# A change to a kernel

A Trainium2 kernel in Tile. Each change is traced through the code before it is run; then its result is given, and at the end why.

## The inputs

From the reference program:

~~~python
D_MODEL = 1024
BATCH = 1
SEQ = 2048
DEPTH = 1
D_MIX = D_MODEL
DN_WIDTH = D_MIX // 2
DN_HEADS = 4
DN_HEAD_DIM = DN_WIDTH // DN_HEADS
CONV_K = 4
DN_CHUNK = 64
SGU_WIDTH = D_MIX - DN_WIDTH
SGU_GROUPS = 4
SGU_GROUP_DIM = SGU_WIDTH // SGU_GROUPS
SGU_CHUNK = 128
IN_COLS = 4 * DN_WIDTH + 2 * DN_HEADS + 2 * SGU_WIDTH
MOE_GROUPS = 8
EXPERTS_PER_GROUP = 8
N_EXPERTS = MOE_GROUPS * EXPERTS_PER_GROUP
TOP_K = 2
D_EXPERT = D_MODEL // 2
MOE_BLOCK = 128
DEEPNORM_ALPHA = (2.0 * DEPTH) ** 0.25
DEEPNORM_BETA = (8.0 * DEPTH) ** -0.25
LN_EPS = 1e-5
RMS_EPS = 1e-6
kernel_name = "hybrid_deltanet_sgu_hmoe_deepnorm"
_first_inputs = setup_inputs
_narrow_inputs = setup_inputs
~~~

The reference program's inputs, by name, type and shape:

~~~text
x: float32 [1, 2048, 1024]
w_in: float32 [1, 1024, 3080]
conv_w: float32 [1, 4, 1536]
a_log: float32 [1, 4]
dt_bias: float32 [1, 4]
dn_norm_w: float32 [1, 128]
sgu_ln_g: float32 [1, 512]
sgu_ln_b: float32 [1, 512]
w_spatial: float32 [1, 4, 128, 128]
b_spatial: float32 [1, 4, 128]
w_out: float32 [1, 1024, 1024]
ln1_g: float32 [1, 1024]
ln1_b: float32 [1, 1024]
w_router_group: float32 [1, 1024, 8]
b_router_group: float32 [1, 8]
w_router_expert: float32 [1, 1024, 64]
b_router_expert: float32 [1, 64]
w_gate: float32 [1, 64, 1024, 512]
w_up: float32 [1, 64, 1024, 512]
w_down: float32 [1, 64, 512, 1024]
ln2_g: float32 [1, 1024]
ln2_b: float32 [1, 1024]
~~~

## The kernel

This version passes the check below. Parts that the changes do not touch are left out, as marked.

~~~python
import math
from contextlib import ExitStack
import numpy as np
import concourse.bass as bass
import concourse.tile as tile
from concourse import mybir
from concourse.masks import make_identity
F32 = mybir.dt.float32
FR = mybir.dt.float32r
BF = mybir.dt.bfloat16
I32 = mybir.dt.int32
U32 = mybir.dt.uint32
# ... lines 13 to 15 left out
PSUM = bass.MemoryType.PSUM
P = 128
D = 1024
S = 2048
NT = S // P
CH = 512
NCH = S // CH
TPC = CH // P
H = 4
KD = D // P
NE = 64
# ... lines 27 to 30 left out
NF = 4
NBIG = 5
RUN = (NE - NF - NBIG) // NBIG
BLOCKS = NF + NBIG * (RUN + 2)
# ... lines 35 to 41 left out
class Threads:
# ... lines 43 to 45 left out
    def add(self, gen, prio, delay=0):
        s = [prio, self.t + delay, gen, True]
        self.side.append(s)
        self.side.sort(key=lambda x: x[0])
        return s
    def step(self, s):
        r = next(s[2], None)
        if r is None:
            s[3] = False
            self.side.remove(s)
            return
        pe, lat = r
        self.t = max(self.t, s[1]) + pe
        s[1] = self.t + lat
    def ready(self):
        for s in self.side:
# ... lines 62 to 73 stand in the diff
    def finish(self, *streams):
        self.until(lambda: not any(s[3] for s in (streams or self.side)))
    def until(self, cond):
        while not cond():
            s = self.ready()
            if s is None:
                s = min(self.side, key=lambda x: x[1])
            self.step(s)
class K:
    def __init__(self, tc, ins, out, scr):
        self.tc, self.nc, self.i, self.out, self.scr = tc, tc.nc, ins, out, scr
    def split(self, hi, lo, src):
        nc = self.nc
        nc.scalar.activation(hi, src, AF.Copy)
        nc.vector.tensor_tensor(lo, src, hi.bitcast(F32), OP.subtract)
    def mm3(self, out, xh, xl, wh, wl, start, stop):
        nc = self.nc
        nc.tensor.matmul(out, xh, wh, start=start, stop=False)
        nc.tensor.matmul(out, xh, wl, start=False, stop=False)
        nc.tensor.matmul(out, xl, wh, start=False, stop=stop)
    def consts(self, pool):
# ... lines 95 to 101 left out
    def mixer(self, base, keep, moe_load):
        tc, nc, I = self.tc, self.nc, self.i
        ident = self.ident
        hb = [P, H, P]
        CB = 16
        NB = P // CB
# ... lines 108 to 110 left out
        right = ExitStack()
        left = ExitStack()
        def pool(ctx, name, bufs, side, space=None):
            kw = {"space": space} if space is not None else {}
            return ctx.enter_context(tc.tile_pool(name=name, bufs=bufs, side=side, reuse_waits="tile", **kw))
        fp = pool(right, "m_f", 4, "right")
        tp = pool(right, "m_t", 2, "right")
        sp = pool(right, "m_s", 2, "right")
        psall = ExitStack()
        psb = pool(psall, "m_pb", 4, "left", PSUM)
        psd = pool(psall, "m_pd", 4, "left", PSUM)
        cp = pool(left, "m_c", 1, "left")
        xp = pool(left, "m_x", 4, "left")
        wp = pool(left, "m_w", 2, "left")
        bp = pool(left, "m_b", 2, "left")
        def prefill():
            if prefills:
                dst, src = prefills.pop()
# ... lines 129 to 131 left out
        def rows(v):
            return bc(v.unsqueeze(2), hb)
        class Feed:
            def __init__(f, wp, pieces, parts, depth=2, ahead=2, width=WP):
                f.parts, f.width = parts, width
                f.wp, f.src, f.raw, f.out, f.depth, f.ahead = wp, list(pieces), [], [], depth, ahead
                f.next_load = f.next_split = f.next_get = 0
                f.limit = len(f.src)
            def load(f):
                while f.next_load < len(f.src) and f.next_load < f.next_split + f.depth:
                    ap, n, width, dst = f.src[f.next_load]
                    r = f.wp.tile([P, f.width], F32, tag="raw", bufs=f.depth, name="wr")
                    rv = r[:, :n * width].rearrange("p (k n) -> p k n", k=n)
                    nc.sync.dma_start(rv, ap)
                    f.raw.append(rv)
                    f.next_load += 1
            def split(f):
                ap, n, width, dst = f.src[f.next_split]
                if dst is None:
                    hi = f.wp.tile([P, f.width], FR, tag="hi", bufs=f.parts, name="whi")[:, :n * width].rearrange("p (k n) -> p k n", k=n)
                    lo = f.wp.tile([P, f.width], FR, tag="lo", bufs=f.parts, name="wlo")[:, :n * width].rearrange("p (k n) -> p k n", k=n)
                else:
                    hi, lo = dst()
                f.load()
                self.split(hi, lo, f.raw.pop(0))
                f.out.append((hi, lo))
                f.next_split += 1
                f.load()
            def get(f):
                f.next_get += 1
                while f.next_split < min(f.limit, f.next_get + f.ahead):
                    f.split()
                return f.out.pop(0)
        GV = [(0, 4), (4, 4)]
        def xtile():
            return (xp.tile([P, 2, CH], FR, tag="xh", name="xh"), xp.tile([P, 2, CH], FR, tag="xl", name="xl"))
        def pieces(c):
            xq = [(I["xT"][c, :, 2 * q:2 * q + 2, :], 2, CH, xtile) for q in range(4)]
            wv = [(I["w_v"][0, :, k:k + n, :], n, 260, None) for k, n in GV]
            pcs = [xq[0], wv[0], xq[1], xq[2], wv[1], xq[3]]
# ... lines 172 to 178 stand in the diff
        feed.split()
        ones = cp.tile([P, P], F32, name="ones")
        nc.vector.memset(ones, 1.0)
        tri = cp.tile([P, P], F32, name="tri")
        nc.gpsimd.affine_select(tri, ones, pattern=[[1, P]], compare_op=OP.is_ge, fill=0.0,
                                base=0, channel_multiplier=-1)
        gts = cp.tile([P, P], F32, name="gts")
        nc.gpsimd.affine_select(gts, ones, pattern=[[-1, P]], compare_op=OP.is_gt, fill=0.0,
                                base=0, channel_multiplier=1)
        convw = cp.tile([P, 12, 4], F32, name="convw")
        nc.sync.dma_start(convw, I["conv_w"])
        alog = cp.tile([P, H], F32, name="alog")
        nc.sync.dma_start(alog, I["a_log"].partition_broadcast(P))
        dtb = cp.tile([P, H], F32, name="dtb")
        nc.sync.dma_start(dtb, I["dt_b"].partition_broadcast(P))
        sgg = cp.tile([P, H], F32, name="sgg")
        nc.sync.dma_start(sgg, I["sgu_g"])
        sgb = cp.tile([P, H], F32, name="sgb")
        nc.sync.dma_start(sgb, I["sgu_b"])
        dnw = cp.tile([P, 1], F32, name="dnw")
        nc.sync.dma_start(dnw, I["dn_w"])
        wsT = cp.tile(hb, F32, name="wsT")
        nc.sync.dma_start(wsT, I["w_sp"])
        cst = cp.tile(hb, F32, name="cst")
        nc.sync.dma_start(cst.rearrange("p g t -> p (g t)"), I["b_sp"].partition_broadcast(P))
# ... lines 204 to 209 left out
        St = [sp.tile(hb, F32, name=f"S{z}", bufs=1) for z in range(2)]
        def setup():
            nc.gpsimd.affine_select(wsT, wsT, pattern=[[0, H], [1, P]], compare_op=OP.is_ge, fill=0.0,
                                    base=0, channel_multiplier=-1)
# ... lines 214 to 217 left out
            for b in (16, 32, 64):
                t = cp.tile([P, P], F32, name=f"blk{b}")
                tv = t.rearrange("p (a c) -> p a c", c=b)
                nc.gpsimd.affine_select(tv, ones.rearrange("p (a c) -> p a c", c=b),
                                        pattern=[[-b, P // b], [0, b]], compare_op=OP.is_ge,
                                        fill=0.0, base=0, channel_multiplier=1)
                nc.gpsimd.affine_select(tv, tv, pattern=[[b, P // b], [0, b]], compare_op=OP.is_ge,
                                        fill=0.0, base=b - 1, channel_multiplier=-1)
# ... lines 226 to 231 left out
            nc.gpsimd.affine_select(id16, bc(ones[:, 0:1].unsqueeze(2), [P, CB, CB]), pattern=[[1, CB], [-1, CB]],
                                    compare_op=OP.is_equal, fill=0.0, base=0, channel_multiplier=0)
            nc.scalar.activation(alog, alog, AF.Exp)
        def setup_cst():
            pr = psd.tile([P, 512], F32, tag="dn", name="prs")
            nc.tensor.matmul(pr, ones, wsT.rearrange("p g t -> p (g t)"), start=True, stop=True)
            for g in range(H):
                nc.vector.scalar_tensor_tensor(cst[:, g, :], pr[:, g * P:(g + 1) * P], sgb[:, g:g + 1], cst[:, g, :],
                                               OP.mult, OP.add)
        prefills = []
        tv = self.scr["tab"].rearrange("(p r) c -> p (r c)", p=P)
        for z in range(2):
            prefills.append((tv[:, z * 2048:(z + 1) * 2048], bc(fill.unsqueeze(1), [P, 4, 512])))
        def four(lhsT, rhs, name):
            p = psd.tile(hb, F32, tag="dn", name=name)
# ... lines 247 to 249 left out
        def tfour(src, name):
            p = psd.tile(hb, F32, tag="dn", name=name)
# ... lines 252 to 262 left out
        def xpiece(o, q):
            while len(o.xh) <= q:
                h, l = o.feed.get()
                o.xh.append(h), o.xl.append(l)
        def tokmajor(o, width, fin):
            ps = [psb.tile([P, 512], F32, tag="big", name="pz") for _ in range(TPC)]
            for k in range(KD):
                xpiece(o, k // 2)
                if k % 4 == 0:
                    hi, lo = o.feed.get()
                for t in range(TPC):
                    ts = slice(t * P, (t + 1) * P)
                    self.mm3(ps[t][:, :width], xsl(o.xh, k, ts), xsl(o.xl, k, ts), hi[:, k % 4, :], lo[:, k % 4, :],
                             k == 0, k == KD - 1)
                    yield 3 * width * 0.42
            for t in range(TPC):
                fin(t, ps[t])
        def chmajor(o, fin, last=False):
            hi, lo = o.feed.get()
            if o.late is not None:
                o.late()
                o.late = None
            ps = psb.tile([P, 512], F32, tag="big", name="pm")
            for k in range(KD):
                self.mm3(ps, hi[:, k, :], lo[:, k, :], xsl(o.xh, k, slice(0, CH)), xsl(o.xl, k, slice(0, CH)),
                         k == 0, k == KD - 1)
                yield 650
                if last and k in (2, 3, 5) and o.feed.next_split < len(o.feed.src):
                    o.feed.split()
            fin(ps)
        def conv(o, m, out):
            def fin(ps):
                pj = bp.tile([P, CH + 3], F32, tag="pj", name="pj")
                nc.gpsimd.tensor_copy(pj[:, :3], carry[:, m, :])
                nc.scalar.activation(pj[:, 3:], ps, AF.Copy)
                nc.scalar.activation(out, ps, AF.Copy, scale=convw[:, m, 3:4])
                nc.gpsimd.tensor_copy(carry[:, m, :], pj[:, CH:])
                for j in range(3):
                    nc.vector.scalar_tensor_tensor(out, pj[:, j:j + CH], convw[:, m, j:j + 1], out, OP.mult, OP.add)
                o.late = lambda: nc.scalar.activation(out, out, AF.Silu)
            return chmajor(o, fin)
        def start(c):
# ... lines 305 to 311 stand in the diff
                done(prev.vp)
            o.ba = sp.tile([P, TPC, 8], F32, tag="ba", name="ba", bufs=1)
            o.vg = [bp.tile([P, 512], F32, tag="kv", name="vg", bufs=5) for _ in range(TPC)]
            def fin0(t, ps):
                nc.vector.tensor_copy(o.ba[:, t, :], ps[:, :8])
                nc.scalar.activation(o.vg[t][:, :252], ps[:, 8:260], AF.Gelu_apprx_tanh)
            def fin1(t, ps):
                nc.scalar.activation(o.vg[t][:, 252:], ps[:, :260], AF.Gelu_apprx_tanh)
            def finu(h):
                return lambda ps: nc.scalar.activation(o.uT[:, h, :], ps, AF.Gelu_apprx_tanh)
# ... lines 322 to 326 left out
            if prev is not None:
# ... lines 328 to 334 left out
        def main_b(o, prev, side, done):
            before = [after(prev.sc)] if prev is not None else []
            ga = side(chain(*before, gates(o)), 2)
            ks = []
            for h in range(H):
                if h == 1:
                    done(o.gt)
                prefill()
                ks.append(bp.tile([P, CH], F32, tag="kv", name="kT", bufs=5))
                yield from conv(o, h, ks[h])
            before = [after(prev.sc)] if prev is not None else []
            kt = side(chain(*before, ktrans(o, ks)), 1, 6000)
            kp = side(chain(after(kt), after(ga), kprep(o)), 1, 6000)
            vs = []
# ... lines 349 to 354 stand in the diff
                yield from conv(o, 4 + h, v)
            o.vp = side(vprep(o, vs), 3, 6000)
            o.mrg = side(chain(after(kp), merge(o)), 1)
# ... lines 358 to 363 stand in the diff
                done(*prev.outs)
            o.zT = fp.tile([P, H, CH], F32, tag="zT", name="zT", bufs=1)
            def finz(h):
                def f(ps):
                    nc.scalar.activation(o.zT[:, h, :], ps, AF.Silu)
                    nc.vector.tensor_scalar(o.zT[:, h, :], o.zT[:, h, :], dnw, None, op0=OP.mult)
                return f
            for h in range(H):
                prefill()
                yield from chmajor(o, finz(h), h == H - 1)
        def gate_norm(o):
            o.mv, o.rs = [], []
            for t in range(TPC):
                mv = sp.tile([P, H, 2], F32, tag="mv", bufs=4, name="mv")
                for g in range(H):
                    st = sp.tile([P, 6], F32, tag="st", name="st")
                    nc.vector.bn_stats(st, o.vg[t][:, g * P:(g + 1) * P])
                    nc.vector.bn_aggr(mv[:, g, :], st)
                rs = sp.tile([P, H], F32, tag="rs", bufs=4, name="rs")
                nc.vector.tensor_scalar(rs, mv[:, :, 1], LN_EPS, None, op0=OP.add)
                self.rpow(rs, rs, H)
                o.mv.append(mv), o.rs.append(rs)
                yield 0, 1500
            for t in range(TPC):
                for g in range(H):
                    gs = slice(g * P, (g + 1) * P)
# ... lines 390 to 392 left out
        def gating(o):
            for t in range(TPC):
# ... lines 395 to 400 left out
                nc.sync.dma_start(self.scr["yT"][o.c, :, 4:8, t * P:(t + 1) * P], yt)
        def gates(o):
            ba = o.ba
            g3 = sp.tile(sh, F32, tag="g3", name="g3", bufs=1)
            ab = sp.tile(sh, F32, tag="gab", name="gab", bufs=1)
            mx = sp.tile(sh, F32, tag="gmx", name="gmx", bufs=1)
            be = sp.tile(sh, F32, tag="be", name="be", bufs=1)
            bsq = o.bsq = sp.tile(sh, F32, tag="bsq", name="bsq", bufs=1)
# ... lines 409 to 421 left out
            pg = psd.tile([P, 512], F32, tag="dn", name="pg")
# ... lines 423 to 425 left out
            o.eg = sp.tile([P, 3, TPC, H], F32, tag="eg", name="eg")
# ... lines 427 to 429 left out
            for t in range(TPC):
                gm = tp.tile(hb, F32, tag="ta", bufs=5, name="gm")
                nc.vector.tensor_tensor(gm, mask(tri), rows(g3[:, t, :]), OP.mult)
                gms.append(gm)
            yield 500, 1500
            for t in range(TPC):
# ... lines 436 to 439 left out
                nc.gpsimd.affine_select(d, d, pattern=[[0, H], [1, P]], compare_op=OP.is_ge, fill=0.0,
                                        base=0, channel_multiplier=-1)
# ... lines 442 to 489 left out
        def merge(o):
# ... lines 491 to 493 left out
            pr = sp.tile([P, CB, CB], F32, tag="pr", name="pr", bufs=1)
# ... lines 495 to 536 left out
            for t in range(0, TPC, 2):
# ... lines 538 to 555 left out
                for z in range(2):
                    T = fp.tile(hb, F32, tag="T", name="T")
# ... lines 558 to 567 left out
        def qprep(o):
# ... lines 569 to 576 left out
            o.rq2 = sp.tile([P, TPC, H], F32, tag="rq2", name="rq2")
            nc.vector.tensor_tensor(o.rq2, rq, rq, OP.mult)
        def attn(o):
            o.at = []
            for t in range(TPC):
                tsl = slice(t * P, (t + 1) * P)
                pa = four(lambda h: o.ktT[t][:, h, :], lambda h: o.qT[h][:, tsl], "pa")
                nc.vector.tensor_tensor(o.dec[t], pa, o.dec[t], OP.mult)
                o.at.append(o.dec[t])
                yield 870, 0
        def scan(o):
            o.outs = []
            SL = 3500
            def out(t, y, ro):
                nc.vector.tensor_tensor(ro, ro, o.rq[:, t, :], OP.mult)
                nc.vector.tensor_tensor(y, y, rows(ro), OP.mult)
# ... lines 593 to 597 left out
                nc.sync.dma_start(self.scr["yT"][o.c, :, 0:4, t * P:(t + 1) * P], yt)
            for t in range(TPC):
                tsl = slice(t * P, (t + 1) * P)
# ... lines 601 to 603 left out
                nc.vector.tensor_tensor(R, pp, rows(o.eg[:, 0, t, :]), OP.mult)
                nc.vector.tensor_tensor(R, o.vb[t], R, OP.subtract)
                po = four(lambda h: o.qT[h][:, tsl], lambda h: S0[:, h, :], "po")
                nc.gpsimd.tensor_tensor(o.kt[t], o.kt[t], rows(o.eg[:, 1, t, :]), OP.mult)
                yield 1740, SL
                y = tp.tile(hb, F32, tag="o", name="o")
                nc.vector.tensor_tensor(y, po, rows(o.eg[:, 0, t, :]), OP.mult)
# ... lines 611 to 620 left out
                ro = sp.tile([P, H], F32, tag="ro", name="ro")
# ... lines 622 to 625 left out
                o.outs.append(run.add(out(t, y, ro), 1, 5000))
                yield 1740, SL
        run = Threads()
# ... lines 629 to 631 left out
        for c in range(NCH):
            if prev is not None:
                prev.sc = run.add(chain(after(prev.mrg), after(prev.qp), attn(prev), scan(prev)), 0)
            run.main(main_a(o, prev, run.add, run.finish))
            run.main(main_b(o, prev, run.add, run.finish))
            prev, o = o, (start(c + 1) if c + 1 < NCH else None)
        run.finish(prev.mrg, prev.qp)
        run.finish()
        while prefills:
            prefill()
        left.close()
        cp2 = pool(base, "o_c", 1, "left")
        yp = pool(base, "o_y", 4, "left")
# ... lines 645 to 650 stand in the diff
        nc.sync.dma_start(b1, I["ln1_b"].partition_broadcast(P))
        wr = cp2.tile([P, KD, 72], F32, name="wr")
        nc.sync.dma_start(wr, I["w_r"])
        br = cp2.tile([P, 72], F32, name="br")
        nc.sync.dma_start(br, I["b_r"].partition_broadcast(P))
        io64 = cp2.tile([P, NE], F32, name="io64")
        nc.gpsimd.iota(io64, pattern=[[1, NE]], base=0, channel_multiplier=0, allow_small_or_imprecise_dtypes=True)
        rec = cp2.tile([P, NT, 2, 4], I32, name="rec")
        nc.gpsimd.iota(rec[:, :, :, 0], pattern=[[P, NT], [0, 2]], base=0, channel_multiplier=1)
        nc.gpsimd.iota(rec[:, :, :, 2], pattern=[[2 * P, NT], [1, 2]], base=0, channel_multiplier=2)
        for j in range(2):
            nc.vector.memset(rec[:, :, j, 3].bitcast(F32), ALPHA if j == 0 else 0.0)
        onesb = cp2.tile([P, P], BF, name="onesb")
        nc.vector.memset(onesb, 1.0)
        lts = cp2.tile([P, P], BF, name="lts")
        nc.gpsimd.affine_select(lts, onesb, pattern=[[1, P]], compare_op=OP.is_gt, fill=0.0,
                                base=0, channel_multiplier=-1)
# ... lines 668 to 691 stand in the diff
            o.xr, o.ln, o.done, yy = [], 0, 0, []
            o.st = sp2.tile([P, TPC, 2, 6], F32, tag="st", name="st2")
            def residual(t):
                rows_of.append((o, t))
                if len(rows_of) > NXR:
                    v, z = rows_of[-1 - NXR]
                    run.until(lambda: v.done > z)
                tt = c * TPC + t0 + t
                o.xr.append(bp2.tile([P, D], F32, tag="xr", bufs=NXR, name="xr"))
                nc.sync.dma_start(o.xr[t], I["x"][tt * P:(tt + 1) * P, :])
            for z in range(0, 2, halves):
                ps = [[psb.tile([P, 512], F32, tag="big", name="po2") for _ in range(halves)] for _ in range(nt)]
# ... lines 704 to 714 stand in the diff
                    for t in range(nt):
# ... lines 716 to 728 stand in the diff
                        nc.vector.scalar_tensor_tensor(o.xr[t][:, zz], o.xr[t][:, zz], ALPHA, ps[t][h], OP.mult, OP.add)
            side(norm(o), 1)
            bc = side(logits(o), 2, 19000)
            o.rt = side(chain(after(bc), *([after(o.before.rt)] if o.before is not None else []), route(o)), 3)
        def norm(o):
            c, t0, nt = o.unit
            mv = sp2.tile([P, TPC, 2], F32, tag="mv", name="mv2")
            rs = sp2.tile([P, 2, TPC], F32, tag="rs", name="rs2")
            for t in range(nt):
                for z in range(2):
                    if z == 1 or nt < TPC:
                        nc.vector.bn_stats(o.st[:, t, z, :], o.xr[t][:, z * 512:(z + 1) * 512])
                nc.vector.bn_aggr(mv[:, t, :], o.st[:, t])
            nc.vector.tensor_scalar(rs[:, 0, :nt], mv[:, :nt, 1], LN_EPS, None, op0=OP.add)
            self.rpow(rs[:, 0, :nt], rs[:, 0, :nt], nt)
            yield 0, 1000
            nc.vector.scalar_tensor_tensor(rs[:, 1, :nt], mv[:, :nt, 0], -1.0, rs[:, 0, :nt], OP.mult, OP.mult)
            for t in range(nt + 1):
                if t < nt:
# ... lines 748 to 754 left out
        def logits(o):
            c, t0, nt = o.unit
            t0 += c * TPC
            o.pl = psd.tile([P, TPC, 72], F32, tag="dn", name="pl")
            for t, xr in enumerate(o.xr):
                while o.ln <= t:
                    yield 0, 500
                hT = bp2.tile([P, KD, P], F32, tag="hT", name="hT")
# ... lines 763 to 766 left out
                nc.sync.dma_start(self.scr["h"][(t0 + t) * P:(t0 + t + 1) * P, :], xr)
                o.done = t + 1
                for k in range(KD):
                    nc.tensor.matmul(o.pl[:, t, :], hT[:, k, :], wr[:, k, :], start=k == 0, stop=k == KD - 1)
                yield 1000, 0
        def route(o):
            c, t0, nt = o.unit
            lg = sp2.tile([P, TPC, 72], F32, tag="lg", name="lg")[:, :nt]
            nc.vector.tensor_tensor(lg, o.pl[:, :nt], bc(br.unsqueeze(1), [P, nt, 72]), OP.add)
# ... lines 776 to 801 stand in the diff
                       allow_small_or_imprecise_dtypes=True)
        nc.gpsimd.iota(code[:, :, RUN:], pattern=[[1, NBIG], [0, 2]], base=1000, channel_multiplier=0,
                       allow_small_or_imprecise_dtypes=True)
        base = cp.tile(per, F32, name="pbase")
        nc.gpsimd.iota(base[:, :, :RUN + 1], pattern=[[0, NBIG], [0, RUN + 1]], base=0, channel_multiplier=NE,
                       allow_small_or_imprecise_dtypes=True)
        nc.gpsimd.iota(base[:, :, RUN + 1:], pattern=[[0, NBIG], [0, 1]], base=P * NE, channel_multiplier=NE,
                       allow_small_or_imprecise_dtypes=True)
        nc.gpsimd.iota(keep["rows"][:, :NF], pattern=[[1, NF]], base=0, channel_multiplier=NE)
        ecol = cp.tile([NE, P], BF, name="ecol")
        nc.gpsimd.iota(ecol, pattern=[[0, P]], base=0, channel_multiplier=1, allow_small_or_imprecise_dtypes=True)
        ep = cp.tile([NE, 1], F32, name="ep")
# ... lines 814 to 819 stand in the diff
        nc.tensor.matmul(pcc, eacc, onesb[:, 0:1], start=True, stop=True)
        key = cp.tile([P, NE], F32, name="pkey")
        nc.vector.scalar_tensor_tensor(key, pc, float(NE), io64, OP.mult, OP.subtract)
        top = cp.tile([P, 8], F32, name="ptop")
        nc.vector.max(top, key[:, NF:])
        kc = cp.tile([NE, 1], F32, name="kc")
        nc.vector.scalar_tensor_tensor(kc, pcc, float(NE), ep, OP.mult, OP.subtract)
        fl = cp.tile([NE, 2], F32, name="fl")
        nc.vector.tensor_scalar(fl[:, 1:2], kc, top[:NE, NBIG - 1:NBIG], None, op0=OP.is_ge)
        nc.vector.tensor_tensor(fl[:, 1:2], fl[:, 1:2], other, OP.mult)
        nc.vector.tensor_tensor(fl[:, 0:1], other, fl[:, 1:2], OP.subtract)
        flb = cp.tile([NE, 2], BF, name="flb")
        nc.vector.tensor_copy(flb, fl)
        pr = psd.tile([NE, 2], F32, tag="dn", name="prk")
        nc.tensor.matmul(pr, lts[:NE, :NE], flb, start=True, stop=True)
        rk = cp.tile([NE, 2], F32, name="rk")
        nc.vector.scalar_tensor_tensor(rk[:, 0:1], pr[:, 0:1], 1.0, fl[:, 0:1], OP.add, OP.mult)
        nc.vector.scalar_tensor_tensor(rk[:, 1:2], pr[:, 1:2], 1001.0, fl[:, 1:2], OP.add, OP.mult)
        cc = cp.tile([NE, 1], F32, name="cc")
        nc.vector.scalar_tensor_tensor(cc, rk[:, 0:1], -1.0, rk[:, 1:2], OP.add, OP.add)
        hit = cp.tile([NE, LB], BF, name="phit")
        flat = "p a b -> p (a b)"
        nc.vector.tensor_scalar(hit, code[:NE].rearrange(flat), cc, None, op0=OP.is_equal)
        pp = psd.tile([P, LB], F32, tag="dn", name="pperm")
        nc.tensor.matmul(pp, ecol, hit, start=True, stop=True)
        nc.vector.tensor_copy(keep["perm"], pp[0:1, :])
        nc.vector.tensor_tensor(keep["rows"][:, NF:], pp, base.rearrange(flat), OP.add)
        nb, ov = cp.tile([P, NE], I32, name="nb"), keep["ov"]
# ... lines 848 to 850 left out
        nc.vector.tensor_scalar(keep["big"], key, top[:, NBIG - 1:NBIG], None, op0=OP.is_ge)
        nc.vector.memset(keep["big"][:, :NF], 0.0)
        nc.vector.tensor_scalar(ov, ov, -1.0, None, op0=OP.add)
        nc.vector.tensor_tensor(ov, ov, keep["big"], OP.subtract)
# ... lines 855 to 857 left out
        nc.vector.tensor_copy(keep["n"], t)
    def route(self, t0, lg, sp, psd, io64, rec, onesb, lts, eacc, scat):
        tc, nc = self.tc, self.nc
        T = lg.shape[1]
        def s3(n, tag, dt=F32):
            return sp.tile([P, TPC, n], dt, tag=tag, name=tag)[:, :T]
# ... lines 864 to 871 left out
        nc.vector.tensor_tensor(oh, bc(io64[:, 0:8].unsqueeze(1), [P, T, 8]), bc(gf, [P, T, 8]), OP.is_equal)
# ... lines 873 to 942 left out
    def phase3(self, ctx, keep, gb):
        tc, nc, I = self.tc, self.nc, self.i
# ... lines 945 to 948 left out
        cp = ctx.enter_context(tc.tile_pool(name="p3c", bufs=1))
        wp = ctx.enter_context(tc.tile_pool(name="p3w", bufs=LEAD + 1))
        tp = ctx.enter_context(tc.tile_pool(name="p3t", bufs=2))
        ps_g = ctx.enter_context(tc.tile_pool(name="p3pg", bufs=4, space=PSUM))
        ps_d = ctx.enter_context(tc.tile_pool(name="p3pd", bufs=2, space=PSUM))
# ... lines 954 to 1008 left out
        def load1(i, k):
            if i < NF:
                return self.load1(i, k)
            r = self.rp.tile([P, D], F32, tag="raw", name="er")
            if i < BLOCKS:
                if k == 0:
                    expert[0] = nc.values_load(keep["perm"][0:1, i - NF:i - NF + 1], engines=[mybir.EngineType.SP],
                                               min_val=0, max_val=NE - 1)
                nc.sync.dma_start(r, I["w_e"][bass.ds(expert[0], 1), :, k, :].rearrange("a p n -> (a p) n"))
            else:
                nc.gpsimd.indirect_dma_start(out=r, out_offset=None, in_=we, in_offset=ioff(lists[0][:, i - BLOCKS, k:k + 1]),
                                             bounds_check=NE * P * 12 - 1, oob_is_err=False)
            return r
# ... lines 1022 to 1024 left out
        def run(lo, hi, ring):
            seg, todo = {}, []
# ... lines 1027 to 1036 left out
            def loads():
# ... lines 1038 to 1041 left out
            def split():
                if queue:
                    i, k = queue.pop(0)
                    hi_, lo_ = wp.tile([P, D], FR, tag="hi", name="ehi"), wp.tile([P, D], FR, tag="lo", name="elo")
                    self.split(hi_, lo_, seg[i].ws[k])
                    seg[i].parts.append((hi_, lo_))
                    if not seg[i].keeps:
                        held[0] -= 1
                    loads()
            def slots(g):
                if g is not None:
                    i = g.i
                    table(i, keep["rows"][:, i:i + 1] if i < BLOCKS else lists[0][:, i - BLOCKS, 12:13])
            def rows(g):
                if g is not None:
                    nc.gpsimd.indirect_dma_start(out=XG[g.i % NX], out_offset=None, in_=self.scr["h"],
                                                 in_offset=ioff(g.idx[:, 0:1]), bounds_check=S - 1, oob_is_err=False)
            def transp(g):
                if g is None:
                    return
                g.xh = tp.tile([P, KD, P], FR, tag="xh", name="exh")
                g.xl = tp.tile([P, KD, P], FR, tag="xl", name="exl")
                for z in range(2):
# ... lines 1065 to 1067 left out
                    zs = slice(4 * z, 4 * z + 4)
                    self.split(g.xh[:, zs, :], g.xl[:, zs, :], pt)
            def residual(g):
                if g is not None:
                    g.f = tp.tile([P, D], F32, tag="f", name="f", bufs=3)
                    nc.scalar.activation(g.f, XG[g.i % NX], AF.Identity, scale=g.idx[:, 3:4].bitcast(F32))
            def gate_up(g, k):
# ... lines 1075 to 1078 left out
                self.mm3(g.pg, g.xh[:, k, :], g.xl[:, k, :], hi_[:, :DE], lo_[:, :DE], k == 0, k == KD - 1)
                self.mm3(g.pu, g.xh[:, k, :], g.xl[:, k, :], hi_[:, DE:], lo_[:, DE:], k == 0, k == KD - 1)
# ... lines 1081 to 1084 left out
            def hidden_t(g):
                if g is None:
# ... lines 1087 to 1093 left out
            def down(g, z):
                if g is None:
                    return
                g.pd.append(ps_d.tile([P, 512], F32, tag="dn", name="epd"))
                for k in range(4):
                    nc.tensor.matmul(g.pd[z], g.hT[:, k, :], g.ws[8 + k][:, z * 512:(z + 1) * 512], start=k == 0, stop=k == 3)
                if z == 1 and not g.keeps:
                    held[0] -= 4
                    loads()
            def weigh(g, z):
                if g is None:
                    return
                zz = slice(z * 512, (z + 1) * 512)
                nc.vector.scalar_tensor_tensor(g.f[:, zz], g.pd[z], g.idx[:, 1:2].bitcast(F32), g.f[:, zz], OP.mult, OP.add)
                if z == 1:
                    ins = nc.gpsimd.indirect_dma_start(out=self.scr["y"], out_offset=ioff(g.idx[:, 2:3]), in_=g.f,
                                                       in_offset=None, bounds_check=2 * S - 1, oob_is_err=False)
                    ins = getattr(ins, "ins", ins)
                    for other in scatters:
                        tc.declare_no_dep(ins, other, reason="a row belongs to one slot")
                    scatters.append(ins)
# ... lines 1115 to 1122 stand in the diff
            for i in range(lo, hi + 1):
                g, before, nxt = (seg.get(j) for j in (i, i - 1, i + 1))
                for k in range(KD):
                    split()
                    if k == 0:
                        residual(g)
                    if k == 1:
                        slots(seg.get(i + 4))
                    if i == BLOCKS - 1 and k < 2:
                        nc.sync.dma_start(gb[k], I[("ln2_g", "ln2_b")[k]].partition_broadcast(P))
                    if k == 2:
                        hidden_t(before)
                        rows(seg.get(i + 2))
# ... lines 1136 to 1141 left out
                    if g is not None:
                        gate_up(g, k)
                if g is not None:
                    hidden(g)
        with tc.manual_schedule():
            run(0, BLOCKS, keep["ring"])
        reg = nc.alloc_registers("blocks")
        nc.regs_load(reg, keep["n"][0:1, 0:1])
        n = nc.snap(reg, min_val=0, max_val=32)
        with tc.If(n > 0):
            with tc.manual_schedule():
                scatters.clear()
                further()
                run(BLOCKS, BLOCKS + NU, {})
        with tc.If(n > NU):
            with tc.For_i(NU, n, 1):
                with tc.manual_schedule():
# ... lines 1159 to 1161 left out
                    run(BLOCKS, BLOCKS + 1, {})
                    nc.vector.tensor_copy(lists[1], lists[0])
                    nc.vector.tensor_copy(lists[0][:, :NL], lists[1][:, 1:])
    def norm2(self, ctx, g2, b2):
        tc, nc, I = self.tc, self.nc, self.i
        NB = 8
        yp = ctx.enter_context(tc.tile_pool(name="p4y", bufs=NB))
        sp = ctx.enter_context(tc.tile_pool(name="p4s", bufs=4))
        y = self.scr["y"].rearrange("(t j) d -> t j d", j=2)
        def load(t):
            f = yp.tile([P, 2, D], F32, tag="y", name="y4")
            nc.sync.dma_start(f, y[t * P:(t + 1) * P])
            return f
        def stats(t, f):
            o = f[:, 0, :]
            nc.vector.tensor_tensor(o, o, f[:, 1, :], OP.add)
            st, rs = sp.tile([P, 2, 6], F32, tag="st", name="st4"), sp.tile([P, 2], F32, tag="rs", name="rs4")
            for z in range(2):
                nc.vector.bn_stats(st[:, z, :], o[:, z * 512:(z + 1) * 512])
            mv = sp.tile([P, 2], F32, tag="mv", name="mv4")
# ... lines 1182 to 1193 left out
        with tc.manual_schedule():
            todo = [load(t) for t in range(NB)]
            work = []
            for t in range(NT + 2):
                if t < NT:
                    work.append(stats(t, todo.pop(0)))
                if 2 <= t:
                    store(*work[t - 2])
                    if t - 2 + NB < NT:
                        todo.append(load(t - 2 + NB))
                if 1 <= t <= NT:
                    apply(*work[t - 1])
    def run(self):
        tc = self.tc
        with ExitStack() as ctx:
            cp = ctx.enter_context(tc.tile_pool(name="base", bufs=1, side="left"))
            self.consts(cp)
            keep = {"perm": cp.tile([1, BLOCKS - NF], I32, name="perm"), "rows": cp.tile([P, BLOCKS], I32, name="rows"),
                    "ov": cp.tile([P, NE], F32, name="ov"), "big": cp.tile([P, NE], F32, name="big"),
                    "n": cp.tile([P, 1], I32, name="n")}
            ring = ExitStack()
            with ExitStack() as base:
                with tc.manual_schedule():
                    self.mixer(base, keep, lambda: self.ring(ring))
            with ExitStack() as c4:
                p4 = c4.enter_context(tc.tile_pool(name="p4c", bufs=1))
                gb = [p4.tile([P, D], F32, name=n) for n in ("g2", "b2")]
                with ExitStack() as c3:
                    self.phase3(c3, keep, gb)
                ring.close()
                self.norm2(c4, *gb)
    def ring(self, ctx):
        self.rp = ctx.enter_context(self.tc.tile_pool(name="p3r", bufs=NR, side="right", reuse_waits="tile"))
    def load1(self, i, k):
        r = self.rp.tile([P, D], F32, tag="raw", name="er")
        self.nc.sync.dma_start(r, self.i["w_e"][i, :, k, :])
        return r
def layout(inputs):
# ... lines 1232 to 1235 left out
    o["xT"] = x.T.reshape(KD, P, NCH, CH).transpose(2, 1, 0, 3)
    w = a["w_in"][0]
    order = np.r_[512:1024, 1024:1536, 0:512, 1536:2048, 2056:2568]
    o["w_q"] = w[:, order].reshape(KD, P, 20, P).transpose(2, 1, 0, 3)
    order = np.r_[2048:2056, 2568:3080]
    o["w_v"] = w[:, order].reshape(KD, P, 2, 260).transpose(2, 1, 0, 3)
# ... lines 1242 to 1247 left out
    o["w_out"] = a["w_out"][0].reshape(KD, P, D).transpose(1, 0, 2)
    for n in ("ln1_g", "ln1_b", "ln2_g", "ln2_b"):
        o[n] = a[n][0]
    o["w_r"] = np.concatenate([a["w_router_group"][0], a["w_router_expert"][0]], 1).reshape(KD, P, 72).transpose(1, 0, 2)
    o["b_r"] = np.concatenate([a["b_router_group"][0], a["b_router_expert"][0]])
    gu = np.concatenate([a["w_gate"][0], a["w_up"][0]], 2).reshape(NE, KD, P, D)
    dn = a["w_down"][0].reshape(NE, DE // P, P, D)
    o["w_e"] = np.concatenate([gu, dn], 1).transpose(0, 2, 1, 3)
    return {k: np.ascontiguousarray(v) for k, v in o.items()}
_IN_ORDER = ["x", "xT", "w_q", "w_v", "conv_w", "w_sp", "b_sp", "sgu_g", "sgu_b", "dn_w", "a_log", "dt_b", "w_out",
             "ln1_g", "ln1_b", "ln2_g", "ln2_b", "w_r", "b_r", "w_e"]
def kernel(**inputs):
    import concourse.bacc as _bacc
    from concourse.bass_utils import run_bass_kernel_spmd as _run
    arrays = layout(inputs)
    nc = _bacc.Bacc("TRN2", target_bir_lowering=False, num_devices=1)
    ins = {k: nc.dram_tensor("in_" + k, v.shape, F32, kind="ExternalInput").ap() for k, v in arrays.items()}
    out = nc.dram_tensor("out_0", (S, D), F32, kind="ExternalOutput").ap()
    with tile.TileContext(nc) as tc:
        scr = {"yT": tc.dram_tile([NCH, P, KD, CH], F32, name="scr_yT"),
# ... lines 1268 to 1273 stand in the diff
    return r.results[0]["out_0"].reshape(1, S, D)
~~~

## The check

Each version is built for the chip and then run in the instruction-level simulator with its race detector on. The run must end, and the outputs must be finite and agree with the reference within bounds. A version can fail by a data race, a semaphore race, a deadlock, NaN or inf, wrong values, a read of memory that it has not written, or a refusal by the build. The simulator fills memory that was never written with NaN and refuses most reads of bytes that still belong to an earlier tile. Tile gives a tile its slot at its first write; tiles of one tag take their slots in the order in which the code first writes them, while other ready work may be reordered; a deadlock over slots is found when the kernel is built.

## Change 1, to the kernel above

~~~diff
--- before.py
+++ after.py
@@ -62,12 +62,12 @@
             if s[1] <= self.t:
                 return s
         return None
-    def main(self, gen):
+    def main(self, gen, most=2):
         for pe in gen:
             self.t += pe
             s = self.ready()
             n = 0
-            while s is not None and n < 2:
+            while s is not None and n < most:
                 self.step(s)
                 n += 1
                 s = self.ready()
@@ -172,7 +172,13 @@
             pcs += [(I["w_v"][1, :, k:k + n, :], n, 260, None) for k, n in GV]
             pcs += [(I["w_q"][16 + h], KD, P, None) for h in range(H)]
             pcs += [(I["w_q"][m], KD, P, None) for m in range(16)]
+            for j in range(2):
+                pcs.insert(16 + 5 * j, (I["w_out"][:, 2 * c + j:2 * c + j + 1, :], 1, D, None))
             return pcs
+        def part_out(o, j):
+            hi, lo = o.feed.get()
+            nc.sync.dma_start(self.scr["w"][0][:, 2 * o.c + j, :], hi[:, 0, :].bitcast(F32))
+            nc.sync.dma_start(self.scr["w"][1][:, 2 * o.c + j, :], lo[:, 0, :].bitcast(F32))
         feed = Feed(wp, [p for c in range(NCH) for p in pieces(c)], 3)
         feed.load()
         feed.split()
@@ -305,7 +311,7 @@
             o = O()
             o.c = c
             o.xh, o.xl, o.late, o.feed = [], [], None, feed
-            feed.limit = (c + 1) * 28
+            feed.limit = (c + 1) * 30
             return o
         def main_a(o, prev, side, done):
             if prev is not None:
@@ -349,6 +355,8 @@
             for h in range(H):
                 if h == 1:
                     done(kt)
+                if h == 0:
+                    part_out(o, 0)
                 prefill()
                 v = bp.tile([P, CH], F32, tag="kv", name="vT", bufs=5)
                 vs.append(v)
@@ -358,6 +366,8 @@
             o.qT = [fp.tile([P, CH], F32, tag="qT", name="qT") for _ in range(H)]
             for h in range(H):
                 prefill()
+                if h == 0:
+                    part_out(o, 1)
                 yield from conv(o, 8 + h, o.qT[h])
             o.qp = side(qprep(o), 2, 6000)
             if prev is not None:
@@ -645,6 +655,8 @@
         wp2 = pool(base, "o_w", 2, "left")
         bp2 = pool(base, "o_b", 2, "left")
         sp2 = pool(base, "o_s", 1, "left")
+        kst = ExitStack()
+        wpool = pool(kst, "o_v", 1, "left")
         g1 = cp2.tile([P, D], F32, name="g1")
         nc.sync.dma_start(g1, I["ln1_g"].partition_broadcast(P))
         b1 = cp2.tile([P, D], F32, name="b1")
@@ -668,24 +680,35 @@
         eacc = cp2.tile([P, NE], BF, name="eacc")
         nc.vector.memset(eacc, 0.0)
         scat = []
+        plan = self.plan_consts(keep, cp2)
         def ytile(kp, n):
             return lambda: (yp.tile([P, 2, CH], FR, tag="yh", name="yh").rearrange("p a (b n) -> p (a b) n", n=n),
                             yp.tile([P, 2, CH], FR, tag="yl", name="yl").rearrange("p a (b n) -> p (a b) n", n=n))
-        units = [(c, 0, TPC) for c in range(NCH - 1)] + [(NCH - 1, t, 2) for t in range(0, TPC, 2)]
+        units = [(c, 0, TPC) for c in range(NCH - 1)] + [(NCH - 1, 0, 2), (NCH - 1, 2, 1), (NCH - 1, 3, 1)]
+        KEPT = NCH - 2
         pcs = []
         for c, t0, nt in units:
             kp = 1024 // (nt * P)
-            ysl = slice(t0 * P, (t0 + nt) * P)
-            y = [(self.scr["yT"][c, :, k:k + kp, ysl], kp, nt * P, ytile(kp, nt * P)) for k in range(0, KD, kp)]
-            if nt == TPC:
-                w = [(I["w_out"][:, k:k + 2, z * 512:(z + 1) * 512], 2, 512, None) for z in range(2) for k in range(0, KD, 2)]
-                pcs += [p for pr in zip(y, w) for p in pr] + w[4:]
-            else:
-                w = [(I["w_out"][:, k:k + 1, :], 1, D, None) for k in range(KD)]
-                pcs += [y[0]] + w[:kp] + [y[1]] + w[kp:]
-        feed = Feed(wp2, pcs, 2, ahead=1, width=1024)
+            pcs += [(self.scr["yT"][c, :, k:k + kp, t0 * P:(t0 + nt) * P], kp, nt * P, ytile(kp, nt * P)) for k in range(0, KD, kp)]
+        feed = Feed(wp2, pcs, 0, ahead=0, width=1024)
+        wq, kept = [], {}
+        def wload():
+            if not todo:
+                return
+            u, z, k = todo.pop(0)
+            q = [wpool.tile([P, 2, 512], FR, tag=f"w{j}{'' if u < KEPT else (z, k)}", bufs=3 if u < KEPT else 1, name=f"wo{j}") for j in range(2)]
+            for j in range(2):
+                nc.sync.dma_start(q[j].bitcast(F32), self.scr["w"][j][:, k:k + 2, z * 512:(z + 1) * 512])
+            if u == KEPT:
+                kept[z, k] = q
+            wq.append(q)
+        todo = [(u, z, k) for u in range(KEPT + 1) for z in range(2) for k in range(0, KD, 2)]
+        def wget():
+            q = wq.pop(0)
+            if todo and (todo[0][0] < KEPT or kept):
+                wload()
+            return q
         NXR, rows_of = 6, []
-        loads = []
         def main_c(o, side):
             c, t0, nt = o.unit
             kp, halves = 1024 // (nt * P), 1 if nt == TPC else 2
@@ -704,11 +727,10 @@
                 for k in range(KD):
                     if z == 0 and k % kp == 0:
                         yy.append(feed.get())
-                    if halves == 2 or k % 2 == 0:
-                        hi, lo = feed.get()
-                    if z == 0 and k < nt:
-                        if k < 2:
-                            residual(k)
+                    if k % 2 == 0:
+                        w = [kept[h, k] for h in range(2)] if halves == 2 else [wget()]
+                    if z == 0 and k < min(nt, 2):
+                        residual(k)
                     if z == 0 and k >= KD - 2:
                         for t in range(k - KD + 4, nt, 2):
                             residual(t)
@@ -716,13 +738,12 @@
                         ts = slice(t * P, (t + 1) * P)
                         yh, yl = (v[:, k % kp, ts] for v in yy[k // kp])
                         for h in range(halves):
-                            ws = (slice(None), 0, slice(h * 512, (h + 1) * 512)) if halves == 2 else (slice(None), k % 2)
-                            self.mm3(ps[t][h], yh, yl, hi[ws], lo[ws], k == 0, k == KD - 1)
+                            self.mm3(ps[t][h], yh, yl, w[h][0][:, k % 2, :], w[h][1][:, k % 2, :], k == 0, k == KD - 1)
                         yield 650 * halves
+                    if z + halves == 2 and (k + 1) % kp == 0 and feed.next_split < len(pcs):
+                        feed.split()
                     if z == 1 and k < nt:
                         nc.vector.bn_stats(o.st[:, k, 0, :], o.xr[k][:, :512])
-                    if loads:
-                        loads.pop(0)()
                 for t in range(nt):
                     for h in range(halves):
                         zz = slice((z + h) * 512, (z + h + 1) * 512)
@@ -776,26 +797,29 @@
             yield from self.route(c * TPC + t0, lg, sp2, psd, io64, rec, onesb, lts, eacc, scat)
         prev.sc = run.add(chain(attn(prev), scan(prev)), 0)
         before = None
+        for _ in range(2):
+            wload()
         for u, unit in enumerate(units):
             o = O()
             o.unit, o.before = unit, before
-            if u == 2:
+            if u == KEPT:
                 run.finish(prev.sc)
                 run.finish(*prev.outs)
+                kst.close()
                 right.close()
-                moe_load()
-                keep["ring"] = {i: [] for i in range(2)}
-                loads = [lambda i=i, k=k: keep["ring"][i].append(self.load1(i, k)) for i in range(2) for k in range(12)]
-            run.main(main_c(o, run.add))
+                wpool = pool(kst, "o_k", 1, "right")
+                for _ in range(2):
+                    wload()
+            run.main(main_c(o, run.add), 4)
             before = o
-        while loads:
-            loads.pop(0)()
+        kst.close()
+        moe_load()
+        keep["ring"] = {i: [self.load1(i, k) for k in range(12)] for i in range(2)}
         run.finish()
-        self.plan(keep, sp2, cp2, psd, io64, onesb, lts, eacc)
+        self.plan(keep, cp2, psd, plan, io64, onesb, lts, eacc)
         psall.close()
-    def plan(self, keep, sp, cp, psd, io64, onesb, lts, eacc):
+    def plan_consts(self, keep, cp):
         nc = self.nc
-        LB = BLOCKS - NF
         per = [P, NBIG, RUN + 2]
         code = cp.tile(per, F32, name="pcode")
         nc.gpsimd.iota(code[:, :, :RUN], pattern=[[RUN, NBIG], [1, RUN]], base=0, channel_multiplier=0,
@@ -814,6 +838,11 @@
         nc.gpsimd.iota(ep, pattern=[[0, 1]], base=0, channel_multiplier=1, allow_small_or_imprecise_dtypes=True)
         other = cp.tile([NE, 1], F32, name="other")
         nc.vector.tensor_scalar(other, ep, float(NF), None, op0=OP.is_ge)
+        return code, base, ecol, ep, other
+    def plan(self, keep, cp, psd, consts, io64, onesb, lts, eacc):
+        nc = self.nc
+        LB = BLOCKS - NF
+        code, base, ecol, ep, other = consts
         pc = psd.tile([P, NE], F32, tag="dn", name="pc")
         nc.tensor.matmul(pc, onesb, eacc, start=True, stop=True)
         pcc = psd.tile([NE, 1], F32, tag="dn", name="pcc")
@@ -1115,8 +1144,8 @@
             loads()
             for j in range(4):
                 slots(seg.get(lo + j))
-            for j in range(2):
-                rows(seg.get(lo + j))
+                if j < 2:
+                    rows(seg.get(lo + j))
             transp(seg[lo])
             for _ in range(LEAD):
                 split()
@@ -1268,6 +1297,7 @@
                "h": tc.dram_tile([S, D], F32, name="scr_h"),
                "y": tc.dram_tile([2 * S, D], F32, name="scr_y"),
                "blk": [tc.dram_tile([TPC * H, 8, 16, 16], F32, name=f"scr_blk{z}") for z in range(3)],
+               "w": [tc.dram_tile([P, KD, D], F32, name=f"scr_w{z}") for z in range(2)],
                "tab": tc.dram_tile([S * NE, 4], I32, name="scr_tab")}
         K(tc, ins, out, scr).run()
     r = _run(nc, [{"in_" + k: v for k, v in arrays.items()}], core_ids=[0])
~~~

### Trace

1. Inventory, in diff order.
- `Threads.main`: the cap of 2 side steps becomes `most`.
- `pieces`: two `w_out` pieces inserted per chunk. `part_out` stores the split hi/lo to DRAM `scr["w"]`. `feed.limit` goes to 30. `main_b` calls `part_out` before the first v and first q conv.
- New stack `kst`, pool `o_v` (left), later `o_k` (right). `plan` is split into `plan_consts` and `plan`.
- Units become (0,0,4),(1,0,4),(2,0,4),(3,0,2),(3,2,1),(3,3,1). The second Feed carries only yT pieces, with parts 0 and ahead 0. `wload`/`wget`/`kept` bring the weights. `main_c` gets `feed.split()` calls.
- Ring loads move after the last unit. Phase 3 interleaves `rows` with `slots`. `scr["w"]` is declared.

2. Piece order. Per chunk: 6 + 2 + 4 + 16 = 28. `insert(16)` lands after w_q m=0..3 (12..15); `insert(21)` lands after m=4..7, now at 17..20. Consumption: `main_a` takes 12, four K convs take 12..15, `part_out(o, 0)` takes 16, V 17..20, `part_out(o, 1)` 21, Q 22..25, Z 26..29. This equals 30 per chunk, so every `get` receives its own piece. Width is D = 1024, as for `KD, P` pieces, so the raw tile is wide enough.

3. Are the hi/lo slots enough with three buffers? After a `get` one piece is in use and two are ahead. The next `get` splits piece n+3 into the slot of n, whose readers are the two stores in `part_out`, already written in the code. The store waits for an earlier split, and ACT waits for the store; no edge points forward, so no cycle forms.

4. Bytes through `scr["w"]`. Index `2 * o.c + j` covers 0..7 for c = 0..3. The store bitcasts to F32 on a F32 DRAM tile, so no cast is asked of the sync queue; the Trainium skill says casting DMAs belong to GpSimd and that a float32r destination always casts, which `q[j].bitcast(F32)` avoids. Reads `[:, k:k+2, z*512:(z+1)*512]` follow all four chunks' stores in the code, and Tile orders accesses to the DRAM tile. The hi values were rounded by ACT before the trip and lo was written through an FR view, so the matmul gets the same bits. Whether the builder objects to an FR matmul operand last written through a F32 view is not stated.

5. `wload` by hand. `todo` has 3·2·4 = 24 entries. Two loads go before the loop. Trip 1: `wget` pops q0 and loads q2 into the third slot. Trip 2 (k=2): pops q1, loads q3 into q0's slot; q0's matmuls for k=0,1 are already emitted. Trip 14 loads entry 15; then `todo[0][0] == 2` with `kept` empty, so trips 15 and 16 load nothing. `wq` is empty at u=2. There two loads fill kept[0,0] and kept[0,2], and the next six wgets load the rest: 16 tiles, each with its own tag. Units 3 to 5 read `kept[h, k]` for h 0, 1 and even k; all eight exist. `wpool` is rebound in `mixer`'s own scope, so the closure sees the new pool.

6. yT tiles, four slots. Unit 0 gets 4 pieces in z=0. In z=1 the condition `z + halves == 2` and `(k + 1) % kp == 0` splits at k=1,3,5,7, each after the last matmul on the piece whose slot it takes. Total pieces: 4+4+4+2+1+1 = 16. In unit 2 the four splits are pieces 12..15, covering units 3, 4, 5. Shape for nt=1: kp=8, tile `[P,2,512]` viewed `[P,8,128]`. Parts 0 is harmless: every piece has a `dst`.

7. Does a yT load come before its writer? `load` runs to `next_split + 2`. In unit 1, z=1, the splits at k=5 and k=7 bring next_split to 11 and 12, so pieces 12 and 13 are loaded there. They read `yT[3]`, columns 0:256, before the `run.finish(prev.sc)` of u=2. If chunk 3's `out` for t=0,1 were not yet emitted, the load would read unwritten DRAM. In the earlier version `ahead=1` and a depth of 2 kept such loads back: the feed loaded at most three pieces past the last `get`.

8. Testing that with the Threads clock. Each main yield is 650, inside the t loop: a unit is 2·8·4·650 = 41.6 us, so the k=5 split stands at about 78 us of main work alone. `scan` has priority 0 and a step costs 1740 + 3500, plus at most a few hundred for granularity. `attn` is 4·870. Two yields per t are printed and lines 611 to 620 may hold another one or two: 16 to 24 us per t. `out(1)` is then added near 35 to 52 us, ready 5 us later at priority 1. So the stores for t=0 and t=1 are in the code some 20 us ahead. Rows 4:8 come from `gating`, finished by `done(o.gt)` in `main_b`. Pieces 14 and 15 (t=2, 3) load in unit 2, after the finish. The suspicion closes on the clock, with the hidden yields as residue.

9. Residual gating. NXR = 6: row 12 needs row 6 (unit 1), row 14 needs row 8, row 15 row 9; all are in units whose `norm` and `logits` already run. For nt=1, `min(nt, 2)` gives one residual and the second range is empty. `bn_stats` in `norm` does both halves because nt < TPC. PSUM "big": 4, 4 or 2 tiles per z against 4 slots. `self.route` with T=1 passes partly through unseen lines.

10. Space. `o_w` drops hi/lo (2·2·4 KiB = 16) and keeps raw 8 KiB; `o_v` adds 2·3·4 = 24 KiB beside the still-open right pools: net +8 KiB. The total cannot be formed. `o_k` is 64 KiB, after `right.close()` and `o_v`'s close. The ring opens on the right only after `kst.close()`, so the right side stays a stack.

11. Plan. `plan_consts` returns `code, base, ecol, ep, other`, and `plan` unpacks those and redefines `LB`. Dropped `sp` appears in no printed line of `plan`; lines 848 to 850 and 855 to 857 are unseen. `rows(lo + j)` in phase 3 follows `slots(lo + j)`, so `g.idx` is filled first.

12. Weighing. No certain fault appears. The riskiest new access is the early load of `yT[3]` columns 0:256 in unit 1; it closes by priority 0 of `run.add(chain(attn(prev), scan(prev)), 0)` against 78 us of main work. Next comes the 8 KiB growth. The forecast is a pass.

Verdict before the run: it passes the check (chance of passing: 77 in 100).

### Result

The version passed the check.

## Why change 1 passed

A near version deadlocked:

~~~text
DeadlockException: Deadlock detected!
Tile yh_8021 (needed by I-8023, InstActivation from kernel.py::87) is waiting for a slot of tag 'yh' (without tag= or offset=, a tile's tag is its name) of pool 'o_y' (bufs=4); all of that tag's slots are held by yh_7820, yh_7830, yh_7915, yh_7971.
Tile wr_8025 (needed by I-8026, InstDMACopy from kernel.py::145) is waiting for a slot of tag 'raw' of pool 'o_w' (bufs=2); all of that tag's slots are held by wr_7919, wr_7975.
If the tiles on a line above must be live at the same time, raise bufs= for their tag or give some of them another tag.
  line 1293, in kernel: with tile.TileContext(nc) as tc:
~~~

From that version to this one:

~~~diff
--- before.py
+++ after.py
@@ -691,5 +691,5 @@
             kp = 1024 // (nt * P)
             pcs += [(self.scr["yT"][c, :, k:k + kp, t0 * P:(t0 + nt) * P], kp, nt * P, ytile(kp, nt * P)) for k in range(0, KD, kp)]
-        feed = Feed(wp2, pcs, 0, ahead=1, width=1024)
+        feed = Feed(wp2, pcs, 0, ahead=0, width=1024)
         wq, kept = [], {}
         def wload():
@@ -741,4 +741,6 @@
                             self.mm3(ps[t][h], yh, yl, w[h][0][:, k % 2, :], w[h][1][:, k % 2, :], k == 0, k == KD - 1)
                         yield 650 * halves
+                    if z + halves == 2 and (k + 1) % kp == 0 and feed.next_split < len(pcs):
+                        feed.split()
                     if z == 1 and k < nt:
                         nc.vector.bn_stats(o.st[:, k, 0, :], o.xr[k][:, :512])
~~~

The easiest place to break is the reuse of the four `yh` slots across units. A full unit fetches four y pieces in z=0 and reads all of them again in z=1.

In the near version `ahead=1` makes the fourth `get` also split the next unit's first piece, before any z=1 matmul is written. Its activation, likely I-8023, needs a fifth slot. The message shows tag `yh`, `bufs=4`, four holders. The oldest piece still has its z=1 readers ahead, and those likely wait for z=0's PSUM tiles, whose evacuation follows the blocked split on VectorE. The load I-8026 waits as well, because `raw` has two slots and the stuck activation has yet to read one of them.

This version has `ahead=0`, so `get` splits only the piece asked for, and `if z + halves == 2 and (k + 1) % kp == 0` places the next split after the last matmul on the piece whose slot it takes. With halves 1 that is z=1 at k=1, 3, 5, 7; with halves 2 it is z=0.

The earlier kernel kept `ahead=1` safely: four weight pieces (`w[4:]`) followed the y pieces, so the next unit's first y was split only at z=1, k=6. The rule, that a slot is freed by readers the code must be able to reach, comes from the message and the code.

On a chip. No chip run of this version is shown, and a pass in the simulator leaves that open.

The trace in hindsight. The forecast was right. Step 6 decided it: splits at k=1, 3, 5, 7 of z=1, "each after the last matmul on the piece whose slot it takes". The recount agrees: 4+4+4+2+1+1 = 16 pieces, and unit 2 splits 12 to 15. It did not spell out the cycle that an earlier split would make, and step 12 named another access as riskiest.

Step 8 rested on left-out scan yields and a clock estimate; the pass settles that the early `yT` load met written data in this build. It also settles step 10's unformed space total, step 4's doubt about the F32 view, and the unseen lines in steps 9 and 11, for the builder and simulator only.

To carry over. When weight pieces leave a shared prefetch queue, recount how far its look-ahead now reaches into the next unit: where `tc.manual_schedule()` fixes the order and `bufs=` leaves no spare slot, a split that takes a slot must be written after the last reader of the tile holding it if that reader waits for work behind the split, here in the second pass over the same pieces.
